# A change to a kernel

A Trainium2 kernel in Tile for eight cores. Each change is traced through the code before it is run; then its result is given, and at the end why.

## The inputs

From the reference program:

~~~python
D_MODEL = 1024
BATCH = 1
SEQ = 512
DEPTH = 1
N_META = 16
BLOCK_Q = 128
EPS = 1e-6
ROPE_THETA = 10000.0
ATT_HEADS = 8
Q_LORA = 256
KV_LORA = 128
QK_NOPE = 64
QK_ROPE = 32
V_HEAD = 64
D_ATT = ATT_HEADS * V_HEAD
D_CONV = D_MODEL - D_ATT
CONV_WIDTH = 3
D_MIX = D_ATT + D_CONV
IN_COLS = Q_LORA + KV_LORA + QK_ROPE + 3 * D_CONV
PEER_HEADS = 8
N_KEYS = 128
N_EXPERTS = N_KEYS * N_KEYS
D_KEY = 256
PEER_TOPK = 16
PEER_BLOCK = 64
kernel_name = 'hymba_mla_shortconv_peer_layer'
_drawn_inputs = setup_float32
def setup_float32(seed: int = 0) -> dict:
    key = jax.random.key(0)
    ks = jax.random.split(key, 24)
    f32 = jnp.float32
    def nrm(k, shape, scale):
        return jax.random.normal(k, shape, f32) * scale
    def gain(k, shape):
        return 1.0 + 0.02 * jax.random.normal(k, shape, f32)
    return {
        'x': nrm(ks[0], (BATCH, SEQ, D_MODEL), 1.0),
        'meta_tokens': nrm(ks[1], (N_META, D_MODEL), 1.0),
        'norm1_g': gain(ks[2], (DEPTH, D_MODEL)),
        'w_in': nrm(ks[3], (DEPTH, D_MODEL, IN_COLS), D_MODEL ** -0.5),
        'q_norm_g': gain(ks[4], (DEPTH, Q_LORA)),
        'w_uq': nrm(ks[5], (DEPTH, Q_LORA, ATT_HEADS * (QK_NOPE + QK_ROPE)), Q_LORA ** -0.5),
        'kv_norm_g': gain(ks[6], (DEPTH, KV_LORA)),
        'w_ukv': nrm(ks[7], (DEPTH, KV_LORA, ATT_HEADS * (QK_NOPE + V_HEAD)), KV_LORA ** -0.5),
        'conv_w': nrm(ks[8], (DEPTH, CONV_WIDTH, D_CONV), CONV_WIDTH ** -0.5),
        'conv_b': nrm(ks[9], (DEPTH, D_CONV), 0.01),
        'attn_out_g': gain(ks[10], (DEPTH, D_ATT)),
        'conv_out_g': gain(ks[11], (DEPTH, D_CONV)),
        'w_out': nrm(ks[12], (DEPTH, D_MIX, D_MODEL), D_MIX ** -0.5),
        'norm2_g': gain(ks[13], (DEPTH, D_MODEL)),
        'peer_w_query': nrm(ks[14], (DEPTH, D_MODEL, PEER_HEADS * D_KEY), D_MODEL ** -0.5),
        'peer_keys1': nrm(ks[15], (DEPTH, N_KEYS, D_KEY // 2), (D_KEY // 2) ** -0.5),
        'peer_keys2': nrm(ks[16], (DEPTH, N_KEYS, D_KEY // 2), (D_KEY // 2) ** -0.5),
        'peer_u': nrm(ks[17], (DEPTH, N_EXPERTS, D_MODEL), D_MODEL ** -0.5),
        'peer_v': nrm(ks[18], (DEPTH, N_EXPERTS, D_MODEL), PEER_HEADS ** -0.5),
        'final_g': gain(ks[19], (D_MODEL,)),
    }
def setup_float32(seed=0):
    import zlib
    import numpy as np
    out = dict(_drawn_inputs(seed))
    spreads = {}
    factors = {'q_norm_g': 3.458,
     'conv_b': 4.998,
     'attn_out_g': 9.913,
     'conv_out_g': 10.423,
     'norm2_g': 9.596,
     'final_g': 8.05}
    for name, (base, spread) in spreads.items():
        noise = np.random.default_rng([zlib.crc32(name.encode()), seed]).standard_normal(out[name].shape)
        drawn = base * np.exp(spread * noise) if base else spread * noise
        out[name] = __import__('jax').numpy.asarray(drawn.astype(out[name].dtype))
    for name, factor in factors.items():
        out[name] = (out[name] * factor).astype(out[name].dtype)
    return out
def setup_inputs():
    return {k: jnp.asarray(v).astype(jnp.bfloat16) for k, v in setup_float32(0).items()}
~~~

## The kernel

This version passes the check below. Parts that the changes do not touch are left out, as marked.

~~~python
from contextlib import ExitStack
import numpy as np
import ml_dtypes
from concourse import mybir
import concourse.bass as bass
BF = mybir.dt.bfloat16
F32 = mybir.dt.float32
U32 = mybir.dt.uint32
A = mybir.AluOpType
AF = mybir.ActivationFunctionType
AX = mybir.AxisListType
GR = [list(range(8))]
ALL = ("core_a", "core_b", "hbm")
EPS = 1e-6
N_PRE = 12
def input_shard_spec():
    return {
        "x": (None, ALL, None),
        "meta_tokens": (ALL, None),
        "w_uq": (None, None, ALL),
        "w_ukv": (None, None, ALL),
        "peer_w_query": (None, None, ALL),
        "peer_u": (None, ALL, None),
        "peer_v": (None, ALL, None),
    }
# ... lines 26 to 50 left out
def kernel(tc, ins, outs):
    nc = tc.nc
    v_, s_, g_, t_ = nc.vector, nc.scalar, nc.gpsimd, nc.tensor
# ... lines 54 to 60 left out
    def bcasts(*jobs):
        with tc.collective(replica_groups=GR, shared_outs=[j[0] for j in jobs], sems=len(jobs)) as cc:
            incs = [cc.remote_dma_broadcast_einops(o, i, remote_sem=sem, **{kind: pat}) for (o, i, pat, kind), sem in zip(jobs, cc.sems)]
            for (o, _, _, _), sem, inc in zip(jobs, cc.sems, incs):
                cc.wait_inc(sem, inc, acquire=[o])
            return cc.triggers[-1]
    def bcast(*job):
        return bcasts(job)
    def after(inst, dep):
        tc.add_manual_dep(inst.ins, dep.ins.name, mybir.DependencyInfo(mybir.DependencyClass.Sync, mybir.DependencyReason.DATA), reason="order")
        return inst
    with ExitStack() as st:
        sb = st.enter_context(tc.sbuf_pool(name="sb", bufs=1))
        ps = st.enter_context(tc.psum_pool(name="ps", bufs=1))
        early = tc.sbuf_pool(name="ea", bufs=1)
        ea = early.__enter__()
        def pt(tag, shape, dt=F32, bufs=1):
            return ps.tile(shape, dt, name="ps_" + tag, tag=tag, bufs=bufs)
        def pm(shape, dt=F32):
            return pt("m", shape, dt, 3)
        xt = ea.tile([66, 1024], BF, name="xt")
        win = ea.tile([128, 8, 512], BF, name="win")
        wsrc = ins["w_in"][0].rearrange("(k p) c -> p k c", p=128)
        g1r = ea.tile([8, 128], BF, name="g1r")
        ident_t = sb.tile([128, 128], BF, name="ident")
        ident = ident_t[:]
        vecr = ea.tile([23, 128], BF, name="vecr")
        warm = ea.tile([128, 512], BF, name="warm")
        def warm_pe(n):
            w = pt("c0", [128, 512])
            for _ in range(n):
                t_.matmul(w[:], warm[:, 0:128], warm[:], start=True, stop=True)
# ... lines 93 to 107 left out
        tk = ea.tile([128, 66], F32, name="tk")
# ... lines 109 to 111 left out
        wuq0 = ea.tile([128, 2, 96], BF, name="wuq0")
        nc.sync.dma_start(out=wuq0[:], in_=ins["w_uq"][0].rearrange("(k p) c -> p k c", p=128))
        wukv0 = ea.tile([128, 128], BF, name="wukv0")
        nc.sync.dma_start(out=wukv0[:], in_=ins["w_ukv"][0])
        tq = ea.tile([128, 512], F32, name="tq")
        nc.sync.dma_start(out=tq[0:64, :], in_=tq_d[:])
        mk = ea.tile([128, 2, 128], BF, name="mk")
        nc.sync.dma_start(out=mk[:], in_=mk_d[:])
        wcv = ea.tile([128, 8, 192], BF, name="wcv")
        for slot, part in ((0, 1), (1, 0), (2, 2)):
            nc.sync.dma_start(out=wcv[:, :, slot * 64:slot * 64 + 64], in_=wsrc[:, :, bass.ds(pid * 64 + (416 + part * 512), 64)])
        cb = sb.tile([128, 6, 128], BF, name="cb")
# ... lines 124 to 126 left out
        wo = ea.tile([128, 8, 1024], BF, name="wo")
        wq = sb.tile([128, 8, 256], BF, name="wq")
        uT = [sb.tile([128, 8, 128], BF, name="uT%d" % i) for i in range(16)]
        vv = sb.tile([128, 16, 1024], BF, name="vv")
        keys0 = sb.tile([128, 2, 128], BF, name="keys0")
        keysT = sb.tile([128, 2, 128], BF, name="keysT")
        fg = sb.tile([16, 1024], BF, name="fg")
        un = [None] * 16
        gate = [None]
        def load(out, in_):
            i_ = nc.sync.dma_start(out=out, in_=in_)
            if gate[0] is not None:
                after(i_, gate[0])
        def load_u(i):
            un[i] = sb.tile([128, 1024], BF, name="un", bufs=10)
            load(un[i][:], ins["peer_u"][0, i * 128:(i + 1) * 128, :])
# ... lines 143 to 145 left out
        sel = selw[:, 96:112]
        iotaA = cb[:, 1:3, :].rearrange("p a (b k) -> p (a b) k", k=16)
        epst = sb.tile([128, 1], F32, name="epst")
        v_.memset(epst[:], EPS)
        onesf = ea.tile([66, 128], F32, name="onesf")
        v_.memset(onesf[:], 1.0)
        o256 = sb.tile([128, 128], BF, name="o256")
        v_.memset(o256[:], 1.0 / 256)
        o128 = sb.tile([128, 128], BF, name="o128")
        v_.memset(o128[:], 1.0 / 128)
        ones = sb.tile([128, 128], BF, name="ones")
        v_.memset(ones[:], 1.0)
        o1024 = sb.tile([128, 128], BF, name="o1024")
        v_.memset(o1024[:], 1.0 / 1024)
        lat = ea.tile([128, 4, 66], BF, name="lat")
        v_.memset(lat[:], 0.0)
        Vt = ea.tile([128, 4, 128], BF, name="Vt")
        Vm = ea.tile([16, 128], BF, name="Vm")
# ... lines 164 to 166 left out
        identf = ea.tile([66, 66], F32, name="identf")
        v_.tensor_copy(out=identf[:], in_=ident[0:66, 0:66])
        h2hi = sb.tile([128, 8, 4, 32], BF, name="h2hi")
        h2lo = sb.tile([128, 8, 4, 32], BF, name="h2lo")
        wkh = ea.tile([128, 128], BF, name="wkh")
        g_.memset(wkh[:], 0.0)
        ek = ea.tile([64, 128], BF, name="ek")
        g_.memset(ek[:], 0.0)
        g_.tensor_copy(out=ek[:, 0:64], in_=ident[0:64, 0:64])
        def rsqrt_(out, in_):
            p = in_.shape[0]
            s_.activation(out, in_, AF.Ln, bias=epst[0:p, :])
            s_.activation(out, out, AF.Exp, scale=-0.5)
        junk = ea.tile([66, 1024], BF, name="junk")
        msq = ea.tile([66, 1], F32, name="msq")
        s_.activation(junk[:], xt[:], AF.Square, scale=1.0 / 32, accum_out=msq[:])
        r1 = ea.tile([66, 1], F32, name="r1")
        rsqrt_(r1[:], msq[:])
        xps = pm([128, 8, 66], BF)
        for k in range(8):
            t_.transpose(xps[:, k, :], xt[:, k * 128:(k + 1) * 128], ident[0:66, 0:66])
        g1p = pt("S01", [128, 8], BF)
        t_.transpose(g1p[:], g1r[:], ident[0:8, 0:8])
        g1 = ea.tile([128, 8], F32, name="g1")
        v_.tensor_copy(out=g1[:], in_=g1p[:])
        warm_pe(2)
        xTg = ea.tile([128, 8, 66], BF, name="xTg")
        v_.tensor_tensor(out=xTg[:], in0=xps[:], in1=g1[:].unsqueeze(2).broadcast_to([128, 8, 66]), op=A.mult)
        def win_fix(h):
            ks = slice(4 * h, 4 * h + 4)
            v_.tensor_copy(out=win[:, ks, 416:448], in_=win[:, ks, 384:416])
            v_.tensor_scalar(out=win[:, ks, 448:464], in0=win[:, ks, 400:416], scalar1=-1.0, scalar2=None, op0=A.mult)
            v_.tensor_copy(out=win[:, ks, 464:480], in_=win[:, ks, 384:400])
            v_.tensor_scalar(out=win[:, ks, 480:496], in0=win[:, ks, 400:416], scalar1=-1.0, scalar2=None, op0=A.mult)
            v_.tensor_copy(out=win[:, ks, 496:512], in_=win[:, ks, 384:400])
        dg = ea.tile([66, 66], F32, name="dg")
        v_.tensor_scalar(out=dg[:], in0=identf[:], scalar1=r1[:], scalar2=None, op0=A.mult)
        win_fix(0)
        rps = pt("S2", [128, 66])
        t_.matmul(rps[:], onesf[:], dg[:], start=True, stop=True)
        rbc = ea.tile([128, 66], F32, name="rbc")
        s_.activation(rbc[:], rps[:], AF.Copy)
        xTr = ea.tile([128, 8, 66], BF, name="xTr")
        s_.activation(xTr[:], xps[:], AF.Copy)
        xn = ea.tile([128, 8, 66], BF, name="xn")
        xng = ea.tile([128, 8, 66], F32, name="xng")
        g_.tensor_tensor(out=xng[:], in0=xTr[:], in1=rbc[:].unsqueeze(1).broadcast_to([128, 8, 66]), op=A.mult)
        g_.tensor_tensor(out=xn[:], in0=xng[:], in1=g1[:].unsqueeze(2).broadcast_to([128, 8, 66]), op=A.mult)
        wqh = ea.tile([128, 2, 128], BF, name="wqh")
        g_.tensor_copy(out=wqh[:, :, 0:32], in_=wuq0[:, :, 64:96])
        g_.tensor_scalar(out=wqh[:, :, 32:48], in0=wuq0[:, :, 80:96], scalar1=-1.0, scalar2=None, op0=A.mult)
        g_.tensor_copy(out=wqh[:, :, 48:64], in_=wuq0[:, :, 64:80])
        g_.tensor_copy(out=wqh[:, :, 64:128], in_=wuq0[:, :, 0:64])
        g_.tensor_copy(out=wkh[:, 64:128], in_=wukv0[:, 0:64])
        win_fix(1)
        lps = pm([128, 4, 66])
        for k in range(8):
            for m in range(4):
                t_.matmul(lps[:, m, :], win[:, k, m * 128:(m + 1) * 128], xTg[:, k, :], start=(k == 0 and m == 0), stop=(k == 7 and m == 3))
        cc_ = ea.tile([128, 4, 66], F32, name="cc_")
        v_.tensor_tensor(out=cc_[:], in0=lps[:], in1=rbc[:].unsqueeze(1).broadcast_to([128, 4, 66]), op=A.mult)
        sq = ea.tile([128, 3, 66], BF, name="sq")
        s_.activation(sq[:], cc_[:, 0:3, :], AF.Square)
        sps = pt("S01", [128, 2, 66])
        t_.matmul(sps[:, 0, :], o256[:], sq[:, 0, :], start=True, stop=False)
        t_.matmul(sps[:, 0, :], o256[:], sq[:, 1, :], start=False, stop=True)
        t_.matmul(sps[:, 1, :], o128[:], sq[:, 2, :], start=True, stop=True)
        rs = ea.tile([128, 2, 66], F32, name="rs")
        rsqrt_(rs[:], sps[:])
        vps = pt("S2", [128, 23], BF)
        t_.transpose(vps[:], vecr[:], ident[0:23, 0:23])
        vec = sb.tile([128, 23], F32, name="vec")
        v_.tensor_copy(out=vec[:], in_=vps[:])
        kt1 = ea.tile([64, 66], F32, name="kt1")
        kt2 = ea.tile([64, 66], F32, name="kt2")
        v_.tensor_tensor(out=kt1[:], in0=cc_[0:64, 3, :], in1=tk[0:64, :], op=A.mult)
        v_.tensor_tensor(out=kt2[:], in0=cc_[64:128, 3, :], in1=tk[64:128, :], op=A.mult)
        v_.tensor_tensor(out=lat[0:64, 3, :], in0=kt1[:], in1=kt2[:], op=A.add)
        for c in range(3):
            v_.scalar_tensor_tensor(out=lat[:, c, :], in0=cc_[:, c, :], scalar=vec[:, c:c + 1], in1=rs[:, c // 2, :], op0=A.mult, op1=A.mult)
        warm_pe(8)
        latA = ea.tile([128, 8, 4, 66], BF, name="latA")
        xA = ea.tile([128, 8, 8, 66], BF, name="xA")
        gate[0] = bcasts((latA[:], lat[:], "R p c t -> S p R c t", "repeat"), (xA[:], xn[:], "R p c t -> S p R c t", "repeat"))
        load(cb[:], cb_d[:])
        for q4 in range(4):
            for hf in range(2):
                load(wo[64 * hf:64 * hf + 64, 2 * q4:2 * q4 + 2, :],
                     ins["w_out"][0, 512 * hf:512 * hf + 512, :].rearrange("(r p) c -> p r c", p=64)[:, 2 * q4:2 * q4 + 2, :])
        load(keys0[:, 0, :], ins["peer_keys1"][0])
        load(keys0[:, 1, :], ins["peer_keys2"][0])
# ... lines 258 to 260 left out
        iotaX = sb.tile([128, 128, 16], BF, name="iotaX")
        g_.memset(h2hi[:], 0.0)
        g_.memset(h2lo[:], 0.0)
        g_.tensor_copy(out=iotaX[:], in_=iota.unsqueeze(2).broadcast_to([128, 128, 16]))
        cA = pt("c0", [128, 512])
        cB = pt("c1", [128, 512])
        def conv_k(k):
            t_.matmul(cA[:], wcv[:, k, 0:128], xA[:, :, k, 0:64], start=(k == 0), stop=(k == 7))
            t_.matmul(cB[0:64, :], wcv[:, k, 128:192], xA[:, :, k, 0:64], start=(k == 0), stop=(k == 7))
        scale = float(96 ** -0.5)
        qps = pm([128, 512])
        for k in range(2):
            t_.matmul(qps[:], wqh[:, k, :], latA[:, :, k, 0:64], start=(k == 0), stop=(k == 1))
        qT = ea.tile([128, 512], BF, name="qT")
        v_.tensor_tensor(out=qT[:], in0=qps[:], in1=tq[:], op=A.mult)
        kT = ea.tile([128, 528], BF, name="kT")
        kp1 = pm([128, 512])
        kp2 = pt("S3", [128, 16])
        t_.matmul(kp1[:], wkh[:], latA[:, :, 2, 0:64], start=True, stop=False)
        t_.matmul(kp1[:], ek[:], latA[0:64, :, 3, 0:64], start=False, stop=True)
# ... lines 281 to 284 left out
        ckm = ea.tile([128, 16], BF, name="ckm")
        v_.tensor_copy(out=ckm[:].rearrange("p (r t) -> p r t", r=8), in_=latA[:, :, 2, 64:66])
        vps1 = pm([128, 4, 64])
        for r in range(8):
            t_.matmul(vps1[64 * (r % 2):64 * (r % 2) + 64, r // 2, :], latA[:, r, 2, 0:64], wukv0[:, 64:128], start=True, stop=True)
        s01 = pt("S01", [128, 512])
        s2 = pt("S2", [128, 512])
        s3 = pt("S3", [128, 512])
        sreg = [s01[:, 0:128], s01[:, 128:384], s2[:, 0:384], s3[:]]
        qs = [qT[:, qt * 128:(qt + 1) * 128] for qt in range(4)]
        for qt in range(4):
            t_.matmul(s01[:, 384 + 16 * qt:400 + 16 * qt], qs[qt], kT[:, 512:528], start=True, stop=True)
        for qt in range(4):
# ... lines 298 to 302 left out
            t_.matmul(dst, ident, maskq, start=False, stop=True)
        vps2 = pm([16, 64])
        t_.matmul(vps2[:], ckm[:], wukv0[:, 64:128], start=True, stop=True)
        s_.activation(Vt[:, :, 0:64], vps1[:], AF.Copy)
        s_.activation(Vm[:, 0:64], vps2[:], AF.Copy)
        dm = ea.tile([128, 4, 128], BF, name="dm")
        mx = ea.tile([128, 4], F32, name="mx")
        mxm = ea.tile([128, 4], F32, name="mxm")
        nmx = ea.tile([128, 4], F32, name="nmx")
        pay = ea.tile([128, 8, 64], BF, name="pay")
        lz = ea.tile([64, 512], F32, name="lz")
        def rowmax(qt):
            v_.reduce_max(out=mx[:, qt:qt + 1], in_=sreg[qt], axis=AX.X)
        def negmax(qt):
            c_ = slice(qt, qt + 1)
            v_.tensor_scalar(out=nmx[:, c_], in0=mx[:, c_], scalar1=mxm[:, c_], scalar2=-1.0, op0=A.max, op1=A.mult)
        def diag(qt):
            v_.tensor_scalar(out=dm[:, qt, :], in0=ident, scalar1=nmx[:, qt:qt + 1], scalar2=None, op0=A.mult)
        v_.reduce_max(out=mxm[:], in_=s01[:, 384:448].rearrange("p (a b) -> p a b", a=4), axis=AX.X)
        rowmax(0)
        rowmax(1)
# ... lines 324 to 334 left out
        def probs(qt):
            n = (qt + 1) * 128
            sT = pm([128, 512])
            om = sT[0:16, n:n + 128] if qt < 3 else s01[0:16, 0:128]
            for kt in range(qt + 1):
                o = sT[:, kt * 128:(kt + 1) * 128]
# ... lines 341 to 346 left out
            pT = ea.tile([128, n], BF, name="pT%d" % qt)
            pTm = ea.tile([16, 128], BF, name="pTm%d" % qt)
# ... lines 349 to 351 left out
        def values(qt):
            po, pT, pTm = pr[qt]
            t_.matmul(po, Vm[:], pTm[:], start=True, stop=False)
            for kt in range(qt + 1):
                t_.matmul(po, Vt[:, kt, :], pT[:, kt * 128:(kt + 1) * 128], start=False, stop=(kt == qt))
        def zinv(qt):
            z_ = lz[:, qt * 128:(qt + 1) * 128]
            s_.activation(z_, pr[qt][0][64:128, :], AF.Ln)
            s_.activation(z_, z_, AF.Exp, scale=-1.0)
        def attn_out(qt):
            v_.tensor_tensor(out=pay[0:64, 2 * qt:2 * qt + 2, :], in0=pr[qt][0][0:64, :].rearrange("p (s t) -> p s t", s=2),
                             in1=lz[:, qt * 128:(qt + 1) * 128].rearrange("p (s t) -> p s t", s=2), op=A.mult)
# ... lines 364 to 382 left out
        us = ea.tile([128, 514], F32, name="us")
# ... lines 384 to 388 left out
        zf = ea.tile([128, 514], F32, name="zf")
        z = zf[64:128, :]
        v_.tensor_tensor(out=z[:, 0:2], in0=cB[64:128, 0:2], in1=us[64:128, 0:2], op=A.mult)
        v_.tensor_tensor(out=z[:, 2:514], in0=cA[0:64, :], in1=us[0:64, 2:514], op=A.mult)
        cvf = ea.tile([128, 512], F32, name="cvf")
# ... lines 394 to 396 left out
        zinv(2)
        v_.tensor_scalar(out=cva, in0=z[:, 2:514], scalar1=cw(2), scalar2=cw(3), op0=A.mult, op1=A.add)
        attn_out(2)
        v_.scalar_tensor_tensor(out=cva, in0=z[:, 1:513], scalar=cw(1), in1=cva, op0=A.mult, op1=A.add)
        values(3)
        zinv(3)
        v_.scalar_tensor_tensor(out=cva, in0=z[:, 0:512], scalar=cw(0), in1=cva, op0=A.mult, op1=A.add)
        attn_out(3)
        v_.tensor_tensor(out=pay[64:128, :, :].rearrange("p s t -> p (s t)"), in0=cA[64:128, :], in1=cva, op=A.mult)
        rcv = ea.tile([128, 8, 64], BF, name="rcv")
        bcast(rcv[:], pay[:], "R p S f -> S p R f", "rearrange")
        ups = {}
        def trans_pe(i, tag="m"):
            ups[i] = pt(tag, [128, 8, 128], BF, 3 if tag == "m" else 1)
            for k in range(8):
                t_.transpose(ups[i][:, k, :], un[i][:, k * 128:(k + 1) * 128], ident)
        def trans_cp(i, eng):
            if eng is v_:
                v_.tensor_copy(out=uT[i][:], in_=ups[i][:])
            else:
                s_.activation(uT[i][:], ups[i][:], AF.Copy)
        def trans(i, eng, tag="m"):
            trans_pe(i, tag)
            trans_cp(i, eng)
        for i in range(5):
            trans(i, (v_, s_)[i % 2])
        sqm = ea.tile([128, 8, 64], BF, name="sqm")
        s_.activation(sqm[:], rcv[:], AF.Square)
        atg = ea.tile([128, 8, 64], F32, name="atg")
        v_.tensor_tensor(out=atg[:], in0=rcv[:], in1=vec[:, 7:15].unsqueeze(2).broadcast_to([128, 8, 64]), op=A.mult)
        mps = pm([128, 64])
        for k in range(8):
            t_.matmul(mps[:], blk, sqm[:, k, :], start=(k == 0), stop=(k == 7))
        warm_pe(3)
        rsm = ea.tile([128, 64], F32, name="rsm")
        rsqrt_(rsm[:], mps[:])
        mix = ea.tile([128, 8, 64], BF, name="mix")
        v_.tensor_tensor(out=mix[:], in0=atg[:], in1=rsm[:].unsqueeze(1).broadcast_to([128, 8, 64]), op=A.mult)
        wps = pm([128, 8, 64])
        for m in range(8):
            for k in range(8):
                t_.matmul(wps[:, m, :], wo[:, k, m * 128:(m + 1) * 128], mix[:, k, :], start=(k == 0), stop=(k == 7))
        trans_pe(5, "S3")
        trans_pe(6, "c1")
        h2 = ea.tile([128, 8, 64], F32, name="h2")
        v_.tensor_tensor(out=h2[:], in0=wps[:], in1=xTr[:, :, 0:64], op=A.add)
        sq2 = ea.tile([128, 8, 64], BF, name="sq2")
        s_.activation(sq2[:], h2[:], AF.Square)
        hg = ea.tile([128, 8, 64], F32, name="hg")
        v_.tensor_tensor(out=hg[:], in0=h2[:], in1=vec[:, 15:23].unsqueeze(2).broadcast_to([128, 8, 64]), op=A.mult)
        nps = pt("S2", [128, 64])
        for k in range(8):
            t_.matmul(nps[:], o1024[:], sq2[:, k, :], start=(k == 0), stop=(k == 7))
        rs2 = ea.tile([128, 64], F32, name="rs2")
        rsqrt_(rs2[:], nps[:])
        X2, x2 = [], []
        for hf in range(2):
            x2.append(ea.tile([128, 4, 64], BF, name="x2_%d" % hf))
            v_.tensor_tensor(out=x2[hf][:], in0=hg[:, 4 * hf:4 * hf + 4, :], in1=rs2[:].unsqueeze(1).broadcast_to([128, 4, 64]), op=A.mult)
            X2.append(sb.tile([128, 8, 4, 64], BF, name="X2_%d" % hf))
        gate[0] = bcasts(*((X2[hf][:], x2[hf][:], "R p k t -> S p R k t", "repeat") for hf in range(2)))
        X2k = lambda k: X2[k // 4][:, :, k % 4, :]
        h2c = h2[:].rearrange("p m (c t) -> p m c t", c=4)
        v_.tensor_copy(out=h2hi[:, :, :, 0:16], in_=h2c)
        v_.tensor_tensor(out=h2lo[:, :, :, 0:16], in0=h2c, in1=h2hi[:, :, :, 0:16], op=A.subtract)
        kps = pt("S01", [128, 2, 128], BF)
        for h in range(2):
            t_.transpose(kps[:, h, :], keys0[:, h, :], ident)
        v_.tensor_copy(out=keysT[:], in_=kps[:])
# ... lines 466 to 469 left out
        hT = sb.tile([128, 1024], F32, name="hT")
        for h in range(2):
            hps = pt(("c0", "S2")[h], [128, 512])
            for q in range(4):
                for j, part in enumerate((h2hi, h2lo)):
                    t_.matmul(hps[:, q * 128:(q + 1) * 128], part[:, 4 * h + q].rearrange("p c t -> p (c t)"), ident, start=(q == 0 and j == 0), stop=(q == 3 and j == 1))
            if h:
                v_.tensor_copy(out=hT[:, 512:1024], in_=hps[:])
            else:
                s_.activation(hT[:, 0:512], hps[:], AF.Copy)
        crit.__exit__(None, None, None)
        for i in range(N_PRE, 16):
            load_u(i)
        for i in range(16):
            load(vv[:, i, :], ins["peer_v"][0, i * 128:(i + 1) * 128, :])
        load(fg[:], ins["final_g"][:].unsqueeze(0).broadcast_to([16, 1024]))
        early.__exit__(None, None, None)
        wk = st.enter_context(tc.sbuf_pool(name="wk", bufs=2, reuse_waits="tile"))
        actg = [wk.tile([128, 4, 512], BF, name="act%d" % g, bufs=1) for g in range(4)]
        qT2 = wk.tile([128, 2, 4, 128], BF, name="qT2", bufs=1)
        hks, obs, oas, Gr, yrs = {}, {}, {}, {}, {}
        def queries():
            qp = [pm([128, 512]) for _ in range(2)]
            a0 = pm([128, 512])
            for ks in (range(0, 4), range(4, 8)):
                for h in range(2):
                    for k in ks:
                        t_.matmul(qp[h][:], wq[:, k, h * 128:(h + 1) * 128], X2k(k), start=(k == 0), stop=(k == 7))
                m1(0, a0, ks)
            for h in range(2):
                qo = qT2[:, h].rearrange("p c (r t) -> p r c t", r=8)
                qi = qp[h][:].rearrange("p (r c t) -> p r c t", r=8, c=4)
                if h:
                    v_.tensor_copy(out=qo, in_=qi)
                else:
                    s_.activation(qo, qi, AF.Copy)
        def scores(c):
            sp = pm([128, 256])
            for h in range(2):
                t_.matmul(sp[:, h * 128:(h + 1) * 128], qT2[:, h, c, :], keysT[:, h, :], start=True, stop=True)
            sc = wk.tile([128, 2, 128], F32, name="sc%d" % c, bufs=1)
            s_.activation(sc[:].rearrange("p a b -> p (a b)"), sp[:], AF.Copy)
            return sc
        def topk(c, sc):
            v16 = wk.tile([128, 2, 16], F32, name="v16")
            i16 = wk.tile([128, 2, 16], U32, name="i16")
            rep = wk.tile([128, 2, 128], F32, name="rep", bufs=1)
            for h in range(2):
                v_.max(out=v16[:, h, 0:8], in_=sc[:, h, :])
                v_.max_index(out=i16[:, h, 0:8], in_max=v16[:, h, 0:8], in_values=sc[:, h, :])
                v_.match_replace(out=rep[:, h, :], in_to_replace=v16[:, h, 0:8], in_values=sc[:, h, :], imm_value=-3e38)
                v_.max(out=v16[:, h, 8:16], in_=rep[:, h, :])
                v_.max_index(out=i16[:, h, 8:16], in_max=v16[:, h, 8:16], in_values=rep[:, h, :])
            cand = wk.tile([128, 16, 16], F32, name="cand", bufs=1)
            v_.tensor_tensor(out=cand[:], in0=v16[:, 0, :].unsqueeze(2).broadcast_to([128, 16, 16]),
                             in1=v16[:, 1, :].unsqueeze(1).broadcast_to([128, 16, 16]), op=A.add)
            candf = cand[:].rearrange("p a b -> p (a b)")
            best = wk.tile([128, 16], F32, name="best")
            fl = wk.tile([128, 16], U32, name="fl")
            rep2 = wk.tile([128, 256], F32, name="rep2", bufs=1)
            v_.max(out=best[:, 0:8], in_=candf)
            v_.max_index(out=fl[:, 0:8], in_max=best[:, 0:8], in_values=candf)
            v_.match_replace(out=rep2[:], in_to_replace=best[:, 0:8], in_values=candf, imm_value=-3e38)
            v_.max(out=best[:, 8:16], in_=rep2[:])
            v_.max_index(out=fl[:, 8:16], in_max=best[:, 8:16], in_values=rep2[:])
            nb = wk.tile([128, 1], F32, name="nb")
            zz = wk.tile([128, 1], F32, name="zz")
            th = wk.tile([128, 16], F32, name="th")
            th1 = wk.tile([128, 16], F32, name="th1")
            ex = wk.tile([128, 16], F32, name="ex")
            v_.tensor_scalar(out=nb[:], in0=best[:, 0:1], scalar1=-0.5, scalar2=None, op0=A.mult)
            s_.activation(th[:], best[:], AF.Tanh, scale=0.5, bias=nb[:])
            ab = wk.tile([128, 2, 16], U32, name="ab")
            v_.tensor_scalar(out=ab[:, 0, :], in0=fl[:], scalar1=4, scalar2=None, op0=A.logical_shift_right)
            v_.tensor_scalar(out=ab[:, 1, :], in0=fl[:], scalar1=15, scalar2=None, op0=A.bitwise_and)
            abf = wk.tile([128, 2, 16], BF, name="abf")
            v_.tensor_copy(out=abf[:], in_=ab[:])
            i16f = wk.tile([128, 2, 16], BF, name="i16f")
            v_.tensor_copy(out=i16f[:], in_=i16[:])
            oh = wk.tile([128, 2, 16, 16], BF, name="oh", bufs=1)
            for h in range(2):
                v_.tensor_tensor(out=oh[:, h], in0=abf[:, h, :].unsqueeze(1).broadcast_to([128, 16, 16]), in1=iotaA, op=A.is_equal)
            v_.tensor_tensor(out=oh[:], in0=oh[:], in1=i16f[:].unsqueeze(3).broadcast_to([128, 2, 16, 16]), op=A.mult)
            exg = wk.tile([128, 3, 16], BF, name="exg")
            ef = wk.tile([128, 2, 16], F32, name="ef")
            v_.reduce_sum(out=ef[:], in_=oh[:].rearrange("p h a k -> p h k a"), axis=AX.X)
            v_.tensor_copy(out=exg[:, 0:2, :], in_=ef[:])
            v_.tensor_scalar(out=th1[:], in0=th[:], scalar1=-1.0, scalar2=1.0, op0=A.mult, op1=A.add)
            v_.reciprocal(out=th1[:], in_=th1[:])
            v_.scalar_tensor_tensor(out=ex[:], in0=th[:], scalar=1.0, in1=th1[:], op0=A.add, op1=A.mult)
            v_.reduce_sum(out=zz[:], in_=ex[:], axis=AX.X)
            v_.reciprocal(out=zz[:], in_=zz[:])
            v_.tensor_scalar(out=exg[:, 2, :], in0=ex[:], scalar1=zz[:], scalar2=None, op0=A.mult)
            return exg
        def send(exg):
            er = wk.tile([16, 3, 8, 16], BF, name="er")
            bcast(er[:], exg[:], "R (S p) a k -> S p a R k", "rearrange")
            return er
        def onehots(c, er):
            hp = pt("S01", [128, 3, 16], BF)
            for a in range(3):
                t_.transpose(hp[:, a, :], er[:, a].rearrange("p h k -> p (h k)"), ident[0:16, 0:16])
            hk = wk.tile([128, 3, 16], BF, name="hk")
            v_.tensor_copy(out=hk[:], in_=hp[:])
            ob = wk.tile([128, 128, 16], BF, name="ob", bufs=1)
            oa = wk.tile([128, 128, 16], BF, name="oa", bufs=1)
            bc = lambda a: hk[:, a, :].unsqueeze(1).broadcast_to([128, 128, 16])
            v_.tensor_tensor(out=ob[:], in0=iotaX[:], in1=bc(1), op=A.is_equal)
            v_.tensor_tensor(out=oa[:], in0=iotaX[:], in1=bc(0), op=A.is_equal)
            v_.tensor_tensor(out=oa[:], in0=oa[:], in1=bc(2), op=A.mult)
            return ob, oa
        def gates(c, ob, oa):
            Gs = wk.tile([128, 8, 16, 16], BF, name="Gs")
            for q4 in range(4):
                gp = pt(("S2", "S3", "c0", "c1")[q4], [128, 4, 128])
                for q in range(4):
                    tt = q4 * 4 + q
                    t_.matmul(gp[:, q, :], ob[:, :, tt], oa[:, :, tt], start=True, stop=True)
                s_.activation(Gs[:, :, :, q4 * 4:q4 * 4 + 4].rearrange("p s i t -> p t s i"), gp[:].rearrange("p t (s i) -> p t s i", s=8), AF.Copy)
            gr = wk.tile([128, 8, 16, 16], BF, name="gr%d" % c, bufs=1)
            bcast(gr[:].rearrange("p r i t -> p r (i t)"), Gs[:].rearrange("p r i t -> p r (i t)"), "R p S f -> S p R f", "rearrange")
            return gr
        def m1(i, ap_=None, ks=range(8)):
            if ap_ is None:
                ap_ = pm([128, 512])
            for k in ks:
                t_.matmul(ap_[:], uT[i][:, k, :], X2k(k), start=(k == 0), stop=(k == 7))
            if 7 in ks:
                return s_.activation(actg[i // 4][:, i % 4, :], ap_[:], AF.Gelu_apprx_tanh)
        def gated(c):
            GA = []
            for g in range(4):
                ga = wk.tile([128, 4, 8, 16], BF, name="GA%d" % g)
                v_.tensor_tensor(out=ga[:], in0=Gr[c][:, :, 4 * g:4 * g + 4, :].rearrange("p r i t -> p i r t"),
                                 in1=actg[g][:].rearrange("p i (r t) -> p i r t", r=8)[:, :, :, c * 16:(c + 1) * 16], op=A.mult)
                GA.append(ga)
            return GA
        def m2_mm(GA, op_, hs, ii=range(16)):
            for i in ii:
                for h in hs:
                    t_.matmul(op_[h], GA[i // 4][:, i % 4].rearrange("p r t -> p (r t)"), vv[:, i, h * 512:(h + 1) * 512], start=(i == 0), stop=(i == 15))
        def m2_out(c):
            return [pm([128, 512])[:] for h in range(2)] if c % 2 == 0 else [pt("c%d" % h, [128, 512])[:] for h in range(2)]
        def m2(c, GA, mid=None):
            op_ = m2_out(c)
            m2_mm(GA, op_, (0, 1), range(8))
            if mid:
                mid()
            m2_mm(GA, op_, (0, 1), range(8, 16))
            y = wk.tile([128, 1024], BF, name="y")
            s_.activation(y[:, 0:512], op_[0], AF.Copy)
            v_.tensor_copy(out=y[:, 512:1024], in_=op_[1])
            yr = wk.tile([128, 1024], BF, name="yr")
            bcast(yr[:], y[:], "R (S p) f -> S (R p) f", "rearrange")
            return [yr[:, 0:512], yr[:, 512:1024]]
        def m2_half(c, GA, op_, h):
            m2_mm(GA, op_, (h,))
            y = wk.tile([128, 512], BF, name="yh%d" % h, bufs=1)
            s_.activation(y[:, 0:256], op_[h][:, 0:256], AF.Copy)
            v_.tensor_copy(out=y[:, 256:512], in_=op_[h][:, 256:512])
            yr = wk.tile([128, 512], BF, name="yrh%d" % h, bufs=1)
            bcast(yr[:], y[:], "R (S p) f -> S (R p) f", "rearrange")
            return yr[:]
        def resid(c, h):
            fp = pt(("S01", "S2")[h], [16, 512])
            for q in range(4):
                m = h * 4 + q
                o = fp[:, q * 128:(q + 1) * 128]
                t_.matmul(o, h2hi[:, m, c, 0:16], ident, start=(q == 0), stop=False)
                t_.matmul(o, h2lo[:, m, c, 0:16], ident, start=False, stop=False)
            return fp
        def reduce_(c, h, fp, yr, ss):
            t_.matmul(fp[:], sel[:, 0:16], yr, start=False, stop=True)
            fj = wk.tile([16, 512], BF, name="fj", bufs=1)
            s_.activation(fj[:], fp[:], AF.Square, scale=1.0 / 32, accum_out=ss[:, h:h + 1])
        def prescale(fp, f0):
            v_.tensor_tensor(out=f0[:, 0:512], in0=fp[:, 0:512], in1=fg[:, 0:512], op=A.mult)
            return f0[:, 0:512]
        def finish(c, f0, fp, ss):
            rf = wk.tile([16, 1], F32, name="rf")
            v_.tensor_tensor(out=rf[:], in0=ss[:, 0:1], in1=ss[:, 1:2], op=A.add)
            rsqrt_(rf[:], rf[:])
            of = wk.tile([16, 1024], BF, name="of", bufs=1)
            s_.activation(of[:, 0:512], f0, AF.Copy, scale=rf[:])
            v_.scalar_tensor_tensor(out=of[:, 512:1024], in0=fp, scalar=rf[:], in1=fg[:, 512:1024], op0=A.mult, op1=A.mult)
            oall = wk.tile([128, 1024], BF, name="oall")
            bcast(oall[:], of[:], "R p f -> S (R p) f", "repeat")
            dst = outs[0][0].rearrange("(r c t) d -> c r t d", r=8, c=4)[c]
            nc.sync.dma_start(out=dst, in_=oall[:])
        def final(c, yr):
            ss = wk.tile([16, 2], F32, name="ss")
            f = wk.tile([16, 1024], F32, name="f", bufs=1)
            rows = slice(32 * c, 32 * c + 16)
            for h in range(2):
                fp = pt(("S01", "S2")[h], [128, 512])
                t_.matmul(fp[:], selw[:, 96 - 32 * c:224 - 32 * c], yr[h], start=True, stop=True)
                cols = slice(h * 512, (h + 1) * 512)
                v_.tensor_tensor(out=f[:, cols], in0=fp[rows, :], in1=hT[rows, cols], op=A.add)
                fj = wk.tile([16, 512], BF, name="fj", bufs=1)
                s_.activation(fj[:], f[:, cols], AF.Square, scale=1.0 / 32, accum_out=ss[:, h:h + 1])
            finish(c, prescale(f, f), f[:, 512:1024], ss)
        with tc.manual_schedule(engines={mybir.EngineType.PE, mybir.EngineType.DVE}):
            queries()
            scs = [scores(c) for c in range(4)]
            er, oh, yr = {}, {}, {}
            er[0] = send(topk(0, scs[0]))
            er[1] = send(topk(1, scs[1]))
            trans(N_PRE, s_, "c1")
            for i in range(1, 16):
                if N_PRE <= i < 15:
                    trans(i + 1, s_, "c1")
                last_gelu = m1(i)
                if i == 5:
                    oh[0] = onehots(0, er[0])
                    ex2 = topk(2, scs[2])
                if i == 8:
                    Gr[0] = gates(0, *oh[0])
                    er[2] = send(ex2)
                    oh[1] = onehots(1, er[1])
                    ex3 = topk(3, scs[3])
                if i == 12:
                    Gr[1] = gates(1, *oh[1])
                    er[3] = send(ex3)
                    oh[2] = onehots(2, er[2])
            after(s_.preload_act_table_set("natural_log_exp_and_others"), last_gelu)
            GA = gated(0)
            Gr[2] = gates(2, *oh[2])
            oh[3] = onehots(3, er[3])
            def mid():
                Gr[3] = gates(3, *oh[3])
            yr[0] = m2(0, GA, mid)
            yr[1] = m2(1, gated(1))
            final(0, yr[0])
            yr[2] = m2(2, gated(2))
            final(1, yr[1])
            GA, op_ = gated(3), m2_out(3)
            y0 = m2_half(3, GA, op_, 0)
            final(2, yr[2])
            y1 = m2_half(3, GA, op_, 1)
            ss = wk.tile([16, 2], F32, name="ss")
            fp0 = resid(3, 0)
            reduce_(3, 0, fp0, y0, ss)
            f0 = prescale(fp0, wk.tile([16, 1024], F32, name="f", bufs=1))
# ... lines 713 to 716 left out
~~~

## The check

Each version is built for the chip and then run in the instruction-level simulator with its race detector on. The run must end, and the outputs must be finite and agree with the reference within bounds. A version can fail by a data race, a semaphore race, a deadlock, NaN or inf, wrong values, a read of memory that it has not written, or a refusal by the build. The simulator fills memory that was never written with NaN and refuses most reads of bytes that still belong to an earlier tile. Tile gives a tile its slot at its first write; tiles of one tag take their slots in the order in which the code first writes them, while other ready work may be reordered; a deadlock over slots is found when the kernel is built.

## Change 1, to the kernel above

~~~diff
--- before.py
+++ after.py
@@ -510,78 +510,89 @@
             sc = wk.tile([128, 2, 128], F32, name="sc%d" % c, bufs=1)
             s_.activation(sc[:].rearrange("p a b -> p (a b)"), sp[:], AF.Copy)
             return sc
-        def topk(c, sc):
-            v16 = wk.tile([128, 2, 16], F32, name="v16")
-            i16 = wk.tile([128, 2, 16], U32, name="i16")
-            rep = wk.tile([128, 2, 128], F32, name="rep", bufs=1)
-            for h in range(2):
-                v_.max(out=v16[:, h, 0:8], in_=sc[:, h, :])
-                v_.max_index(out=i16[:, h, 0:8], in_max=v16[:, h, 0:8], in_values=sc[:, h, :])
-                v_.match_replace(out=rep[:, h, :], in_to_replace=v16[:, h, 0:8], in_values=sc[:, h, :], imm_value=-3e38)
-                v_.max(out=v16[:, h, 8:16], in_=rep[:, h, :])
-                v_.max_index(out=i16[:, h, 8:16], in_max=v16[:, h, 8:16], in_values=rep[:, h, :])
-            cand = wk.tile([128, 16, 16], F32, name="cand", bufs=1)
-            v_.tensor_tensor(out=cand[:], in0=v16[:, 0, :].unsqueeze(2).broadcast_to([128, 16, 16]),
-                             in1=v16[:, 1, :].unsqueeze(1).broadcast_to([128, 16, 16]), op=A.add)
+        def together(*chains):
+            chains = list(chains)
+            while chains:
+                for ch in list(chains):
+                    if next(ch, None) is None:
+                        chains.remove(ch)
+        v16, i16 = {}, {}
+        def top_a(c, h):
+            sc = scs[c][:, h, :]
+            if h == 0:
+                v16[c] = wk.tile([128, 2, 16], F32, name="v16")
+                i16[c] = wk.tile([128, 2, 16], U32, name="i16")
+            v, i = v16[c], i16[c]
+            yield v_.max(out=v[:, h, 0:8], in_=sc)
+            yield v_.max_index(out=i[:, h, 0:8], in_max=v[:, h, 0:8], in_values=sc)
+            yield v_.match_replace(out=sc, in_to_replace=v[:, h, 0:8], in_values=sc, imm_value=-3e38)
+            yield v_.max(out=v[:, h, 8:16], in_=sc)
+            yield v_.max_index(out=i[:, h, 8:16], in_max=v[:, h, 8:16], in_values=sc)
+        def top_b(c, exg):
+            v16_, i16_ = v16[c], i16[c]
+            cand = wk.tile([128, 16, 16], F32, name="cand")
+            yield v_.tensor_tensor(out=cand[:], in0=v16_[:, 0, :].unsqueeze(2).broadcast_to([128, 16, 16]),
+                                   in1=v16_[:, 1, :].unsqueeze(1).broadcast_to([128, 16, 16]), op=A.add)
             candf = cand[:].rearrange("p a b -> p (a b)")
             best = wk.tile([128, 16], F32, name="best")
             fl = wk.tile([128, 16], U32, name="fl")
-            rep2 = wk.tile([128, 256], F32, name="rep2", bufs=1)
-            v_.max(out=best[:, 0:8], in_=candf)
-            v_.max_index(out=fl[:, 0:8], in_max=best[:, 0:8], in_values=candf)
-            v_.match_replace(out=rep2[:], in_to_replace=best[:, 0:8], in_values=candf, imm_value=-3e38)
-            v_.max(out=best[:, 8:16], in_=rep2[:])
-            v_.max_index(out=fl[:, 8:16], in_max=best[:, 8:16], in_values=rep2[:])
+            i16f = wk.tile([128, 2, 16], BF, name="i16f")
+            yield v_.max(out=best[:, 0:8], in_=candf)
+            yield v_.tensor_copy(out=i16f[:], in_=i16_[:])
+            yield v_.max_index(out=fl[:, 0:8], in_max=best[:, 0:8], in_values=candf)
+            yield v_.match_replace(out=candf, in_to_replace=best[:, 0:8], in_values=candf, imm_value=-3e38)
+            yield v_.max(out=best[:, 8:16], in_=candf)
+            yield v_.max_index(out=fl[:, 8:16], in_max=best[:, 8:16], in_values=candf)
             nb = wk.tile([128, 1], F32, name="nb")
             zz = wk.tile([128, 1], F32, name="zz")
             th = wk.tile([128, 16], F32, name="th")
             th1 = wk.tile([128, 16], F32, name="th1")
             ex = wk.tile([128, 16], F32, name="ex")
-            v_.tensor_scalar(out=nb[:], in0=best[:, 0:1], scalar1=-0.5, scalar2=None, op0=A.mult)
+            yield v_.tensor_scalar(out=nb[:], in0=best[:, 0:1], scalar1=-0.5, scalar2=None, op0=A.mult)
             s_.activation(th[:], best[:], AF.Tanh, scale=0.5, bias=nb[:])
             ab = wk.tile([128, 2, 16], U32, name="ab")
-            v_.tensor_scalar(out=ab[:, 0, :], in0=fl[:], scalar1=4, scalar2=None, op0=A.logical_shift_right)
-            v_.tensor_scalar(out=ab[:, 1, :], in0=fl[:], scalar1=15, scalar2=None, op0=A.bitwise_and)
+            yield v_.tensor_scalar(out=ab[:, 0, :], in0=fl[:], scalar1=4, scalar2=None, op0=A.logical_shift_right)
+            yield v_.tensor_scalar(out=ab[:, 1, :], in0=fl[:], scalar1=15, scalar2=None, op0=A.bitwise_and)
             abf = wk.tile([128, 2, 16], BF, name="abf")
-            v_.tensor_copy(out=abf[:], in_=ab[:])
-            i16f = wk.tile([128, 2, 16], BF, name="i16f")
-            v_.tensor_copy(out=i16f[:], in_=i16[:])
-            oh = wk.tile([128, 2, 16, 16], BF, name="oh", bufs=1)
+            yield v_.tensor_copy(out=abf[:], in_=ab[:])
+            oh = wk.tile([128, 2, 16, 16], BF, name="oh")
             for h in range(2):
-                v_.tensor_tensor(out=oh[:, h], in0=abf[:, h, :].unsqueeze(1).broadcast_to([128, 16, 16]), in1=iotaA, op=A.is_equal)
-            v_.tensor_tensor(out=oh[:], in0=oh[:], in1=i16f[:].unsqueeze(3).broadcast_to([128, 2, 16, 16]), op=A.mult)
-            exg = wk.tile([128, 3, 16], BF, name="exg")
+                yield v_.tensor_tensor(out=oh[:, h], in0=abf[:, h, :].unsqueeze(1).broadcast_to([128, 16, 16]), in1=iotaA, op=A.is_equal)
+            yield v_.tensor_scalar(out=th1[:], in0=th[:], scalar1=-1.0, scalar2=1.0, op0=A.mult, op1=A.add)
+            yield v_.tensor_tensor(out=oh[:], in0=oh[:], in1=i16f[:].unsqueeze(3).broadcast_to([128, 2, 16, 16]), op=A.mult)
+            yield v_.reciprocal(out=th1[:], in_=th1[:])
             ef = wk.tile([128, 2, 16], F32, name="ef")
-            v_.reduce_sum(out=ef[:], in_=oh[:].rearrange("p h a k -> p h k a"), axis=AX.X)
-            v_.tensor_copy(out=exg[:, 0:2, :], in_=ef[:])
-            v_.tensor_scalar(out=th1[:], in0=th[:], scalar1=-1.0, scalar2=1.0, op0=A.mult, op1=A.add)
-            v_.reciprocal(out=th1[:], in_=th1[:])
-            v_.scalar_tensor_tensor(out=ex[:], in0=th[:], scalar=1.0, in1=th1[:], op0=A.add, op1=A.mult)
-            v_.reduce_sum(out=zz[:], in_=ex[:], axis=AX.X)
-            v_.reciprocal(out=zz[:], in_=zz[:])
-            v_.tensor_scalar(out=exg[:, 2, :], in0=ex[:], scalar1=zz[:], scalar2=None, op0=A.mult)
-            return exg
-        def send(exg):
-            er = wk.tile([16, 3, 8, 16], BF, name="er")
+            yield v_.reduce_sum(out=ef[:], in_=oh[:].rearrange("p h a k -> p h k a"), axis=AX.X)
+            yield v_.scalar_tensor_tensor(out=ex[:], in0=th[:], scalar=1.0, in1=th1[:], op0=A.add, op1=A.mult)
+            yield v_.tensor_copy(out=exg[:, 0:2, :], in_=ef[:])
+            yield v_.reduce_sum(out=zz[:], in_=ex[:], axis=AX.X)
+            yield v_.reciprocal(out=zz[:], in_=zz[:])
+            yield v_.tensor_scalar(out=exg[:, 2, :], in0=ex[:], scalar1=zz[:], scalar2=None, op0=A.mult)
+        def choose(c):
+            exg = wk.tile([128, 6, 16], BF, name="exg")
+            together(top_b(c, exg[:, 0:3]), top_b(c + 1, exg[:, 3:6]))
+            er = wk.tile([16, 6, 8, 16], BF, name="er")
             bcast(er[:], exg[:], "R (S p) a k -> S p a R k", "rearrange")
-            return er
-        def onehots(c, er):
+            return [er[:, 0:3], er[:, 3:6]]
+        def columns(er):
             hp = pt("S01", [128, 3, 16], BF)
             for a in range(3):
                 t_.transpose(hp[:, a, :], er[:, a].rearrange("p h k -> p (h k)"), ident[0:16, 0:16])
             hk = wk.tile([128, 3, 16], BF, name="hk")
             v_.tensor_copy(out=hk[:], in_=hp[:])
+            return hk
+        def onehots(hk):
             ob = wk.tile([128, 128, 16], BF, name="ob", bufs=1)
             oa = wk.tile([128, 128, 16], BF, name="oa", bufs=1)
             bc = lambda a: hk[:, a, :].unsqueeze(1).broadcast_to([128, 128, 16])
+            v_.tensor_tensor(out=oa[:], in0=iotaX[:], in1=bc(0), op=A.is_equal)
             v_.tensor_tensor(out=ob[:], in0=iotaX[:], in1=bc(1), op=A.is_equal)
-            v_.tensor_tensor(out=oa[:], in0=iotaX[:], in1=bc(0), op=A.is_equal)
             v_.tensor_tensor(out=oa[:], in0=oa[:], in1=bc(2), op=A.mult)
             return ob, oa
         def gates(c, ob, oa):
             Gs = wk.tile([128, 8, 16, 16], BF, name="Gs")
             for q4 in range(4):
-                gp = pt(("S2", "S3", "c0", "c1")[q4], [128, 4, 128])
+                gp = pm([128, 4, 128]) if q4 == 3 else pt(("S2", "S3", "S01")[q4], [128, 4, 128])
                 for q in range(4):
                     tt = q4 * 4 + q
                     t_.matmul(gp[:, q, :], ob[:, :, tt], oa[:, :, tt], start=True, stop=True)
@@ -652,7 +663,7 @@
             of = wk.tile([16, 1024], BF, name="of", bufs=1)
             s_.activation(of[:, 0:512], f0, AF.Copy, scale=rf[:])
             v_.scalar_tensor_tensor(out=of[:, 512:1024], in0=fp, scalar=rf[:], in1=fg[:, 512:1024], op0=A.mult, op1=A.mult)
-            oall = wk.tile([128, 1024], BF, name="oall")
+            oall = wk.tile([128, 1024], BF, name="oall", bufs=1)
             bcast(oall[:], of[:], "R p f -> S (R p) f", "repeat")
             dst = outs[0][0].rearrange("(r c t) d -> c r t d", r=8, c=4)[c]
             nc.sync.dma_start(out=dst, in_=oall[:])
@@ -671,34 +682,36 @@
         with tc.manual_schedule(engines={mybir.EngineType.PE, mybir.EngineType.DVE}):
             queries()
             scs = [scores(c) for c in range(4)]
-            er, oh, yr = {}, {}, {}
-            er[0] = send(topk(0, scs[0]))
-            er[1] = send(topk(1, scs[1]))
+            hk, oh, yr = {}, {}, {}
+            together(*(top_a(c, h) for c in (0, 1) for h in range(2)))
+            er01 = choose(0)
+            together(*(top_a(c, h) for c in (2, 3) for h in range(2)))
             trans(N_PRE, s_, "c1")
             for i in range(1, 16):
                 if N_PRE <= i < 15:
                     trans(i + 1, s_, "c1")
                 last_gelu = m1(i)
-                if i == 5:
-                    oh[0] = onehots(0, er[0])
-                    ex2 = topk(2, scs[2])
-                if i == 8:
+                if i == 7:
+                    hk[0], hk[1] = columns(er01[0]), columns(er01[1])
+                    oh[0] = onehots(hk[0])
+                if i == 9:
                     Gr[0] = gates(0, *oh[0])
-                    er[2] = send(ex2)
-                    oh[1] = onehots(1, er[1])
-                    ex3 = topk(3, scs[3])
-                if i == 12:
+                    oh[1] = onehots(hk[1])
+                    er23 = choose(2)
+                if i == 11:
                     Gr[1] = gates(1, *oh[1])
-                    er[3] = send(ex3)
-                    oh[2] = onehots(2, er[2])
+                if i == 14:
+                    hk[2], hk[3] = columns(er23[0]), columns(er23[1])
+                    oh[2] = onehots(hk[2])
             after(s_.preload_act_table_set("natural_log_exp_and_others"), last_gelu)
             GA = gated(0)
-            Gr[2] = gates(2, *oh[2])
-            oh[3] = onehots(3, er[3])
+            def mid():
+                Gr[2] = gates(2, *oh[2])
+                oh[3] = onehots(hk[3])
+            yr[0] = m2(0, GA, mid)
             def mid():
                 Gr[3] = gates(3, *oh[3])
-            yr[0] = m2(0, GA, mid)
-            yr[1] = m2(1, gated(1))
+            yr[1] = m2(1, gated(1), mid)
             final(0, yr[0])
             yr[2] = m2(2, gated(2))
             final(1, yr[1])
~~~

### Trace

1. The diff, in order.
 - `topk` goes. `together` steps generators in turn.
 - `top_a` works on `scs[c][:, h, :]` in place with `v16`, `i16`; tile `rep` goes.
 - `top_b` works on `cand` in place; `rep2` goes; `cand` and `oh` take the pool's two slots; small steps are reordered.
 - `choose` replaces `send`: `exg` is [128, 6, 16], `er` is [16, 6, 8, 16], one broadcast per pair of chunks.
 - `columns` (tag `S01`, tile `hk`) is split from `onehots`, which now writes `oa` before `ob`.
 - `gates` moves from `c0`, `c1` to `S01` and one `m` slot.
 - `oall` goes to `bufs=1`.
 - The schedule moves: columns 0 and 1 at i == 7, gates 0 at 9, gates 1 at 11, columns 2 and 3 at 14, gates 2 and 3 as `mid` of `m2(0)` and `m2(1)`.

2. `together` on the first call has chains (0,0), (0,1), (1,0), (1,1). The first trip runs each chain to its `v_.max`. Does (0,1) find `v16[0]`? Chain (0,0) runs first and its `if h == 0` branch stores the tile before its first yield, so the lookup succeeds; (1,1) follows (1,0) likewise. Each trip 2 to 5 issues one further step per chain; the sixth `next` returns None and removes all four. Could a step itself be None and end a chain early? The printed kernel uses the objects instructions return (`last_gelu`, `i_` in `load`), so a yielded instruction is not None.

3. In-place replacement: does any read of the old scores come after `match_replace(out=sc, ...)`? Per chain the order is max, max_index, match_replace, max, max_index. The first index read precedes the overwrite, and the later pair wants the replaced row. Input and output are the same elements at the same addresses, not shifted; the Trainium skill's VectorE page describes damage from a partial overlap, where one port overwrites what the other has yet to read. Here each position is written only by itself. The scores have no other reader, and tags `sc0` to `sc3` are separate. Tile tracks each read after write on the engine, so interleaving changes no value.

4. `v16` and `i16` have two slots and four tiles. The second `together` first writes `v16[2]` in the slot of `v16[0]`. The last readers of that are the `cand` sum, and for `i16[0]` the `i16f` copy, both in `choose(0)`, earlier in the DVE order. The same holds for chunk 3. No wait points forward.

5. `top_b` for chunks c and c+1 holds two each of `cand`, `best`, `fl`, `i16f`, `nb`, `zz`, `th`, `th1`, `ex`, `ab`, `abf`, `oh`, `ef`. With two slots per tag both chains fit at once; a single slot would have been fatal, and the two former `bufs=1` are gone. For `choose(2)` the earlier pair is already consumed on DVE. `th1` now comes after the `oh` comparisons and before its product: it reads `th`, written by the Tanh, which needs `best` and `nb`, both yielded earlier. `reciprocal` precedes `ex`; `ex` precedes `zz`; `zz` precedes `exg[:, 2, :]`. `i16f` is written before the product with `oh`. In `cand`, the first `max_index` again precedes the replacement.

6. Is all of `exg` written before the broadcast? Chain c fills `0:2` and `2` of columns 0:3; chain c+1 does the same in 3:6. All six planes are written. The pattern with a = 6 sends plane a of partition 16S + p to `er[p, a, R, :]` on core S; 8 sources times 16 k fill each plane. `er01[0]` is planes 0:3, and `er[:, a]` is [16, 8, 16], flattened to 128 columns. There are two `er` tiles and two slots, so no slot of that tag is reused; the collective lists `er` in `shared_outs` and its wait acquires it.

7. `columns` is called twice in a row on the one `S01` slot. The second call's transposes wait for the first's DVE copy to `hk`. DVE's next instruction then is exactly that copy, waiting only on the first transposes, so the chain advances. `hk` has two slots: at i == 14 `hk[2]` needs `hk[0]` released by `onehots(hk[0])` at 7, and `hk[3]` needs `onehots(hk[1])` at 9. Both are earlier on DVE.

8. `oa` and `ob` have one slot each. Order: oh0 (7), gates 0 (9), oh1 (9), gates 1 (11), oh2 (14), gates 2 in the first `mid`, oh3 in that `mid`, gates 3 in the second. Every rewrite follows the matmuls that read the former content. Swapping their first writes touches two different tags. Does DVE block PE? At 9 DVE waits in oh1 for gates 0 on PE, whose inputs come from oh0; PE goes on to m1(10) without DVE. `choose(2)` follows on DVE and its result is first wanted by PE at 14. Cross-core waits on `er23` need only that every core reach `choose(2)`, which needs no later collective.

9. PSUM: five single tags plus three `m` slots make eight banks. In m2(0), `op_` takes two `m` slots, so gates 2 takes the third for q4 == 3; is that the last one free? Yes, and ScalarE evacuates it to `Gs` without needing m2(0) to finish. The earlier m1(15) slots are freed by its Gelu. In m2(1), `op_` is `c0`, `c1`; `gates(3)` no longer uses those names, so a held accumulator is not asked for again. `S01` and `S2` are wanted by `final(0)` only after m2(1). A 512-column fp32 tile is 2048 bytes, one bank. Its four start matmuls write disjoint columns without accumulating.

10. `Gs` has two slots; gates 2 reuses that of gates 0 after its send. `Gr[2]` is made in m2(0) and first read in `gated(2)` after `final(0)`; `Gr[3]` is made in m2(1) and read in `gated(3)`. The first `mid` is called before the name is rebound. DVE order around m2(0): gated(0), oh3, the `y` copy, gated(1). oh3 waits on gates 2, which PE issues after eight trips that need only `GA`; no cycle.

11. `oall` with one slot: the second chunk's remote write must wait for the first chunk's output DMA on each core. That DMA depends only on its own completed broadcast, so it ends; the `shared_outs` listing and the acquire tie the remote write to the local release. This costs overlap, not order.

12. Space per partition: `rep` and `rep2` give back 2048 bytes, `oall` 2048; `cand` and `oh` take 2048, `exg` 192, `er` 1536. Net 320 bytes less. The new operands stay on DVE, PE and ACT, and GpSimd gets no PSUM operand.

13. The tail at 713 to 716 is left out; the printed diff leaves it as it was, and the printed callers of `topk`, `send` and the `er` dict were all replaced. Nothing found stands as a fault. The riskiest new access is gates 2 taking an `m` bank while m2(0) holds two; `bufs` of 3 in `pm` closes it. Next is the in-place replacement, closed by the order of the yields. The forecast is a pass, with the remaining doubt on `oall` with a single slot under remote writes.

Verdict before the run: it passes the check (chance of passing: 83 in 100).

### Result

The version passed the check.

## Why change 1 passed

A near version deadlocked:

~~~text
concourse.bass_interp.DeadlockException: Deadlock detected!
Tile ps_c0_1531 (needed by I-1532, InstMatmult from kernel.py::598) is waiting for a slot of tag 'c0' of pool 'ps' (bufs=1); all of that tag's slots are held by ps_c0_1500.
If the tiles on a line above must be live at the same time, raise bufs= for their tag or give some of them another tag.
Core 0, ins I-1533, InstMatmult from kernel.py::598 deadlocked waiting for instruction I-1532, InstMatmult from kernel.py::598 to start in instruction I-1533
Core 0, ins I-1534, InstMatmult from kernel.py::598 deadlocked waiting for instruction I-1532, InstMatmult from kernel.py::598 to start in instruction I-1534
[cut]
~~~

From that version to this one:

~~~diff
--- before.py
+++ after.py
@@ -593,5 +593,5 @@
             Gs = wk.tile([128, 8, 16, 16], BF, name="Gs")
             for q4 in range(4):
-                gp = pt(("S2", "S3", "c0", "c1")[q4], [128, 4, 128])
+                gp = pm([128, 4, 128]) if q4 == 3 else pt(("S2", "S3", "S01")[q4], [128, 4, 128])
                 for q in range(4):
                     tt = q4 * 4 + q
~~~

The easiest place to break is `gates(3)`, which the change moves into `m2(1, gated(1), mid)`. For c = 1, `m2_out` takes `pt("c0", ...)` and `pt("c1", ...)`, each with one slot. These accumulators stay live across `mid()`: trips 8 to 15 still add to them, and the copies to `y` come after that. PE keeps code order under `manual_schedule`.

The near version's `gates` still listed `("S2", "S3", "c0", "c1")`. At q4 == 2 its matmul asked for `c0`; it is the matmul named at I-1532. The slot was held by ps_c0_1500. The message does not say whose tile that is, but its numbers do: two accumulators, sixteen matmuls of trips 0 to 7, `Gs`, and a tile, four matmuls and an activation for each of q4 == 0 and 1 make 31, which is 1531 less 1500. So it is the `op_[0]` of `m2(1)`. That tile is released only after matmuls queued behind I-1532, so the wait closes on itself. The rule, that a new tile of a full tag waits for a release, comes from the message.

The passing line uses `S2`, `S3`, `S01` and one `m` slot. In `m2(1)` none of these holds an accumulator. In `m2(0)` the `op_` tiles hold two of three `m` slots, leaving the third for `gates(2)`.

The kernel before the change listed `c0` and `c1` safely because its only `mid` ran inside `m2(0)`, whose accumulators are `m` tiles. The build-time deadlock left no program to run on a chip.

The trace in hindsight. The forecast was right. Step 9 decided it: "`gates(3)` no longer uses those names, so a held accumulator is not asked for again" is the rule the near version's message confirms.

Two steps have false or loose words. Step 10 says the eight trips "need only `GA`"; `m2_mm` also reads `vv[:, i, h * 512:(h + 1) * 512]`, which comes from DMA. No cycle follows from that.

Step 12 recounts correctly: 4096 bytes returned, 3776 taken, net 320 less.

Step 11's account of how the remote write waits for the peers' `oall` rested partly on unprinted collective behaviour. Its words that the acquire ties the remote write to the local release are loose: `acquire=[o]` makes this core's own later reads and writes of the buffer wait for the count. The pass settles that doubt for the simulator only; the chip is not run.

To carry over. When a callback that allocates PSUM tiles is moved inside an accumulation, list the tags whose accumulators are open at that call and check that the callback asks for none of them beyond their free slots.
